# A change to a kernel

A Trainium2 kernel in Tile. Each change is traced through the code before it is run; then its result is given, and at the end why.

## The inputs

From the reference program:

~~~python
D_MODEL = 1024
BATCH = 1
SEQ = 1024
DEPTH = 1
GDN_HEADS = 4
GDN_HEAD_DIM = 128
GDN_WIDTH = GDN_HEADS * GDN_HEAD_DIM
GDN_CONV = 4
GDN_CHUNK = 64
NSA_Q_HEADS = 8
NSA_KV_HEADS = 2
NSA_HEAD_DIM = 64
NSA_WIDTH = NSA_Q_HEADS * NSA_HEAD_DIM
NSA_KV_WIDTH = NSA_KV_HEADS * NSA_HEAD_DIM
NSA_CMP_LEN = 32
NSA_CMP_STRIDE = 16
NSA_CMP_HIDDEN = 256
NSA_SEL_LEN = 64
NSA_TOPN = 16
NSA_WINDOW = 512
NSA_QBLOCK = 64
NSA_FORCE_SCORE = 1e4
NEG_INF = -1e30
MIX_WIDTH = GDN_WIDTH + NSA_WIDTH
IN_SIZES = (GDN_WIDTH, GDN_WIDTH, GDN_WIDTH, GDN_WIDTH, GDN_HEADS, GDN_HEADS,
            NSA_WIDTH, NSA_KV_WIDTH, NSA_KV_WIDTH, NSA_KV_WIDTH, NSA_KV_WIDTH,
            NSA_KV_WIDTH, NSA_KV_WIDTH, 3 * NSA_Q_HEADS)
IN_WIDTH = 4 * GDN_WIDTH + 2 * GDN_HEADS + NSA_WIDTH + 6 * NSA_KV_WIDTH + 3 * NSA_Q_HEADS
D_FF = 2816
LN_EPS = 1e-5
RMS_EPS = 1e-6
L2_EPS = 1e-6
DN_ALPHA = (2 * DEPTH) ** 0.25
DN_BETA = (8 * DEPTH) ** -0.25
~~~

The reference program's inputs, by name, type and shape:

~~~text
x: float32 [1, 1024, 1024]
ln1_g: float32 [1, 1024]
ln1_b: float32 [1, 1024]
ffn1_wg: float32 [1, 1024, 2816]
ffn1_wu: float32 [1, 1024, 2816]
ffn1_wd: float32 [1, 2816, 1024]
w_in: float32 [1, 1024, 3360]
gdn_conv_w: float32 [1, 4, 1536]
gdn_a_log: float32 [1, 4]
gdn_dt_bias: float32 [1, 4]
gdn_norm_w: float32 [1, 128]
nsa_cmp_pos_k: float32 [1, 32, 64]
nsa_cmp_pos_v: float32 [1, 32, 64]
nsa_cmp_k_w1: float32 [1, 2048, 256]
nsa_cmp_k_w2: float32 [1, 256, 64]
nsa_cmp_v_w1: float32 [1, 2048, 256]
nsa_cmp_v_w2: float32 [1, 256, 64]
w_out: float32 [1, 1024, 1024]
ln2_g: float32 [1, 1024]
ln2_b: float32 [1, 1024]
ffn2_wg: float32 [1, 1024, 2816]
ffn2_wu: float32 [1, 1024, 2816]
ffn2_wd: float32 [1, 2816, 1024]
ln3_g: float32 [1, 1024]
ln3_b: float32 [1, 1024]
~~~

## The kernel

This version passes the check below. Parts that the changes do not touch are left out, as marked.

~~~python
import itertools
import math
from contextlib import ExitStack
import concourse.bass as bass
import concourse.tile as tile
from concourse import mybir
from concourse._compat import with_exitstack
F32 = mybir.dt.float32
F32R = mybir.dt.float32r
BF16 = mybir.dt.bfloat16
U8 = mybir.dt.uint8
AF = mybir.ActivationFunctionType
ALU = mybir.AluOpType
AX = mybir.AxisListType
PSUM = bass.MemoryType.PSUM
P = 128
T = 1024
NT = T // P
D = 1024
ND = D // P
# ... lines 21 to 24 left out
GH = 4
HQ = 8
DH = 64
NC = (T - 32) // 16 + 1
# ... lines 29 to 34 stand in the diff
        self.dram = ctx.enter_context(tc.tile_pool(name="dram", bufs=1, space=bass.MemoryType.DRAM, reuse_waits="tile"))
        self.consts()
        self.big = ctx.enter_context(tc.tile_pool(name="big", bufs=1, reuse_waits="tile"))
    def consts(self):
        nc = self.nc
        c = self.ctx.enter_context(self.tc.tile_pool(name="const", bufs=1, reuse_waits="tile"))
        self.cpool = c
        warm = c.tile([P, 8], F32, name="mhalf", padded_shape=[P, 32])
        self.m_below = c.tile([P, P], BF16, name="m_below")
        self.ident = c.tile([P, P], F32, name="ident")
        nc.gpsimd.memset(self.ident, 0.0)
        nc.gpsimd.affine_select(self.ident, self.ident, pattern=[[-1, P]], compare_op=ALU.not_equal,
                                fill=1.0, base=0, channel_multiplier=1)
        def ramp(name, dtype, inside, fill, cmp, cm, step, t=None):
# ... lines 49 to 55 left out
        with self.tc.tile_pool(name="wps", bufs=1, space=PSUM, reuse_waits="tile") as wps:
            pt = wps.tile([P, P], F32, name="warm")
# ... lines 58 to 68 left out
    def scratch(self, name, shape, dtype=F32):
        if name in self.dbg:
            return self.dbg[name]
        return self.dram.tile(shape, dtype, name=name)
    def split(self, hi, lo, src, hi_eng="act", lo_eng=None):
        nc = self.nc
        if hi_eng == "act":
            nc.scalar.copy(hi, src)
        else:
            nc.vector.tensor_copy(hi, src)
        (lo_eng or nc.vector).tensor_tensor(lo, src, hi, op=ALU.subtract)
    def rsqrt(self, out, src, scale, eps):
        nc = self.nc
        nc.vector.tensor_scalar(out, src, scale, eps, op0=ALU.mult, op1=ALU.add)
# ... lines 83 to 89 stand in the diff
            pt = ps.tile([P, 4, P], F32, name="tp")
            for j in range(4):
                nc.tensor.transpose(pt[:, j, :], self.acc[half * 4 + j][:, kc * P:(kc + 1) * P], self.ident)
# ... lines 93 to 122 stand in the diff
                                     stop=(kc == ND - 1 and i == 2))
        return ps
    def hidden(self, wg, wu, hd, cols, halves, rows, extra):
        nc, tc = self.nc, self.tc
# ... lines 127 to 151 stand in the diff
                else:
                    g, b = cols
                    nc.scalar.activation(out, pt, AF.Identity, bias=b[:, 4 * kh + kc:4 * kh + kc + 1],
                                         scale=g[:, 4 * kh + kc:4 * kh + kc + 1])
                return out
            def put(n, kc, src):
                h, l = X[n, 0][kc], X[n, 1][kc]
                nc.scalar.copy(h, src)
# ... lines 160 to 169 stand in the diff
                    nc.sync.dma_start(raw[:, i * n:(i + 1) * n], src[:, i * n:(i + 1) * n])
                if parts == 1:
                    part(0)
# ... lines 173 to 179 stand in the diff
                    q = lambda i, j: raw[:, 4 * j:4 * j + 4, i * P:(i + 1) * P]
                    u.w11, u.w12, u.w21, u.w22 = q(0, 0), q(0, 1), q(1, 0), q(1, 1)
                    u.s, u.p, u.g, u.w = {}, {}, {}, {}
                    u.adder = nc.gpsimd
                def sum(u, n, a, b, o, e=None):
                    if n in u.s:
                        return
# ... lines 187 to 203 stand in the diff
                                             stop=(kc == 3 and i == 2))
                    return ps
                def do(u, n):
                    add, sub = ALU.add, ALU.subtract
                    if n == 1:
                        u.sum(1, u.w21, u.w22, add)
                        u.sum(2, u.s[1], u.w11, sub)
# ... lines 211 to 284 left out
            both = g, v
            v.gate, v.f = g, 0
            add, sub = ALU.add, ALU.subtract
            f11, f12 = [], aside()
# ... lines 289 to 291 left out
            with tc.manual_schedule(engines=engines):
# ... lines 293 to 297 left out
                with tc.high_priority():
                    for kc in range(4):
                        pt = chunk(0, kc, h0)
                        f11.append(ev())
                        if cols is not None:
                            take(0, kc, pt, f11[kc])
# ... lines 304 to 313 stand in the diff
                    for u in both:
                        u.sum(1, u.w21, u.w22, add, e)
                    for u in both:
                        u.sum(2, u.s[1], u.w11, sub, e)
                    for u in both:
                        u.sum(4, u.w12, u.s[2], sub, e)
                    for u in both:
                        u.sum(3, u.w11, u.w21, sub, e)
                if cols is None:
                    sums()
                g.p[1] = g.run(w1[0], "x11")
                if cols is None:
                    for kc in range(4):
                        put("x21", kc, chunk(1, kc, h0))
# ... lines 328 to 334 stand in the diff
                T = []
                for kc in range(4):
                    pt = chunk(0, kc, h1)
                    if cols is not None:
                        take(0, kc, pt, f12[kc])
                    T.append(ev())
                    tt(T[kc], pt if cols is None else f12[kc], f11[kc], op=sub)
                    if cols is None:
                        take(0, kc, pt, f12[kc])
                g.p[2] = g.run(w2[0], "x21")
                c22 = []
                for kc in range(4):
                    pt = chunk(1, kc, h1)
                    c22.append(pt if cols is None else take(1, kc, pt, ev()))
                    put("x22", kc, c22[kc])
# ... lines 350 to 356 stand in the diff
                    u.p[3] = u.run(w, "x22")
                def ready(n, src, vals, between=None):
                    w = [g.prep(src(g))]
                    for kc in range(4):
                        put(n, kc, vals[kc])
# ... lines 362 to 373 stand in the diff
                go(6, "t2", ready("t2", lambda u: u.s[2], T, lambda: t3(1)))
                t3(2)
                t3(3)
                room("t3", h1)
                w3 = ready("t3", lambda u: u.s[3], f12)
                f21 = [take(1, kc, chunk(1, kc, h0), ev()) for kc in range(4)]
                go(7, "t3", w3)
# ... lines 381 to 398 left out
                for u in both:
                    tt(u.a, u.a, u.p[7], op=add)
                for u in both:
                    h = ev()
                    tt(h, u.a, u.p[5], op=add)
                    u.done(1, 1, h)
                for u in both:
# ... lines 406 to 415 stand in the diff
                    for n in (1, 2, 6, 7, 5, 4, 3) if p == 1 else (1, 6, 2, 7, 5, 4, 3):
                        u.do(n)
# ... lines 418 to 424 stand in the diff
        NQ = NF // 2
        hd = self.scratch(name, [NQ, 7, P, 512])
        self.hidden(wg, wu, hd, cols, halves, rows, extra)
# ... lines 428 to 440 stand in the diff
            ready = resid(tp)
# ... lines 442 to 452 stand in the diff
                return raw(wd[(2 * p + i) * P:(2 * p + i + 1) * P, j * 512:j * 512 + 512])
            def right(n, p):
                if n == 1:
                    b11, b12 = b(p, 0, 0), b(p, 0, 1)
                    tt(tsum[p], b12, b11, op=ALU.subtract)
# ... lines 458 to 465 left out
                if n == 3:
                    b22 = b(p, 1, 1)
                    t3[p] = lp.tile([P, 512], F32, name="t3", tag=f"t3{p}")
                    tt(t3[p], b22, b(p, 0, 1), op=ALU.subtract)
                    return b22
                if n == 2:
                    b21 = b(p, 1, 0)
# ... lines 473 to 479 stand in the diff
                self.split(ah, al, raw(hd[p][{1: 0, 2: 1, 4: 2, 5: 3, 6: 4, 7: 5, 3: 6}[n]]))
                self.split(bh, bl, right(n, p))
                return ah, al, bh, bl
            def mul(ps, ops, t, start, stop):
                ah, al, bh, bl = ops
# ... lines 485 to 490 stand in the diff
                nc.vector.scalar_tensor_tensor(acc[t][:, cs], ps, k, acc[t][:, cs], op0=ALU.mult, op1=ALU.add)
            def half_stats(t, u):
                nc.vector.bn_stats(self.stats[:, t, u, :], acc[t][:, u * 512:u * 512 + 512])
            def rows_of(j):
                return range(4 * halves[j], 4 * halves[j] + 4)
# ... lines 496 to 500 left out
            def product(n, between=None):
                ps = banks()
                for p in range(NQ):
                    ops = operands(n, p)
                    for t in range(4):
                        mul(ps[t], ops, t, p == 0, p == NQ - 1)
                    if between is not None:
                        between(p)
                return ps
# ... lines 510 to 513 left out
            both = [lp.tile([P, 2, 512], F32, name="U", tag="y", bufs=4) for _ in range(2)]
            U = [both[t // 2][:, t % 2, :] for t in range(4)]
# ... lines 516 to 542 left out
            late = 6
# ... lines 544 to 556 left out
            if tail is None:
# ... lines 558 to 560 left out
                with tc.manual_schedule(engines={eng.DVE, eng.Activation, eng.Pool}):
                    last()
# ... lines 563 to 574 stand in the diff
        nc = self.nc
        t = sb.tile([P, D], F32, name=name, bufs=1)
        (q or nc.sync).dma_start(t, vec.partition_broadcast(P))
        if scale is not None:
            nc.scalar.mul(t, t, scale)
        return t
# ... lines 581 to 587 stand in the diff
            return out
        return finish
    def ln_feed(self, half, ps, sb, g, b):
        nc = self.nc
        def finish(kc, cs, pt):
            xt = sb.tile([P, 512], F32, name="xt", tag="silu")
            nc.scalar.activation(xt, pt, AF.Identity, bias=b[:, kc:kc + 1], scale=g[:, kc:kc + 1])
            self.split(self.xh[half][:, kc, :], self.xl[half][:, kc, :], xt, "act" if kc % 2 else "dve")
# ... lines 596 to 610 left out
    def ln_out(self, g, b, out, sb, eps):
        nc = self.nc
        gb, bb = self.bcast(sb, g, "gb", q=nc.gpsimd), self.bcast(sb, b, "bb", q=nc.gpsimd)
        def each(t):
            a = self.acc[t]
            y = sb.tile([P, D], F32, name="y", bufs=4)
            mv, rstd = self.ln_stats(a, self.stats[:, t], eps)
            nc.vector.scalar_tensor_tensor(y, a, mv[:, 0:1], gb, op0=ALU.subtract, op1=ALU.mult)
            for u in range(2):
                cs = slice(u * 512, u * 512 + 512)
# ... lines 621 to 641 stand in the diff
            nc.scalar.copy(xp[:, 3 + h * 512:3 + (h + 1) * 512], pp[h])
        c = sb.tile([P, T], F32, name="cv", bufs=3)
        nc.vector.tensor_scalar(c, xp[:, 0:T], cw[:, b:b + 1], None, op0=ALU.mult)
        for j in range(1, 4):
            nc.vector.scalar_tensor_tensor(c, xp[:, j:j + T], cw[:, j * 12 + b:j * 12 + b + 1], c,
                                           op0=ALU.mult, op1=ALU.add)
# ... lines 648 to 663 stand in the diff
            nc.scalar.mul(qh[:, h * 512:(h + 1) * 512], pp[h], DH ** -0.5)
            nc.vector.scalar_tensor_tensor(ql[:, h * 512:(h + 1) * 512], pp[h], DH ** -0.5, qh[:, h * 512:(h + 1) * 512].bitcast(F32),
                                           op0=ALU.mult, op1=ALU.subtract)
        for h in range(2):
# ... lines 668 to 675 stand in the diff
            self.split(kh[:, h * 512:(h + 1) * 512], kl[:, h * 512:(h + 1) * 512], pp[h])
# ... lines 677 to 690 stand in the diff
        nc.gpsimd.memset(B[:, :, T - 1:], 0.0)
        nc.sync.dma_start(B[0:DH, :, 0:T], src)
        nc.sync.dma_start(B[DH:P, :, 0:T - 1], src[:, :, 1:T])
        posT = self.rows_to_cols(sb, ps, pos.rearrange("(j u) d -> j (u d)", u=2), 16,
# ... lines 695 to 698 left out
        w2d = w2s.rearrange("p c u d -> p c (u d)")
        hid = sb.tile([P, 2, 2, DH], F32, name="hid")
# ... lines 701 to 707 stand in the diff
                                    op0=ALU.add)
            for c in range(2):
# ... lines 710 to 722 left out
            pk = ps.tile([P, 512], F32, name="pr")[:, :P]
# ... lines 724 to 727 left out
        else:
            nc.vector.memset(hid[:, :, :, NC:], 0.0)
            for head in range(2):
                pv = ps.tile([P, 512], F32, name="pr")[:DH, :P]
                for c in range(2):
# ... lines 733 to 739 stand in the diff
        parts = [self.acc_tile(i, [P, 3, n], F32R) for i in range(4)]
        rest = sb.tile([P, 2, 2, n], F32R, name="nwr", tag="cB", padded_shape=[P, 2, 2, 520], bufs=1)
# ... lines 742 to 748 stand in the diff
        for t in range(NT):
            ts = slice(t % 4 * P, t % 4 * P + P)
            xh, xl = self.xh[t // 4], self.xl[t // 4]
            pp = ps.tile([P, 512], F32, name="pr")
            for kc in range(ND):
                wh, wl = room[0][kc // 3][:, kc % 3, :], room[1][kc // 3][:, kc % 3, :]
                for i, (xs, ws) in enumerate(((xh, wh), (xh, wl), (xl, wh))):
                    nc.tensor.matmul(pp[:, :n], xs[:, kc, ts], ws, start=(kc == 0 and i == 0),
                                     stop=(kc == ND - 1 and i == 2))
            src = pp[:, :256].rearrange("p (b h d) -> p b h d", b=2, h=2)
# ... lines 759 to 765 stand in the diff
        self.zT = self.scratch("zT", [4, P, T])
        self.qd = self.scratch("qd", [HQ, P, T])
        self.kd = self.scratch("kd", [2, 2, P, T])
        self.cd = self.scratch("cd", [2, P, T])
        self.od = self.scratch("od", [GH, P, T])
        self.gts = self.mid.tile([P, NT, 32], F32, name="gts")
# ... lines 772 to 790 stand in the diff
                for b in range(4):
                    self.conv_block(8 + b)
                with tc.tile_pool(name="gc", bufs=1, reuse_waits="tile") as c1, tc.tile_pool(name="gb", bufs=2, reuse_waits="tile") as gb:
# ... lines 794 to 813 left out
    def attend(self, w_out):
        nc, tc = self.nc, self.tc
        eng = mybir.EngineType
        zd = self.scratch("zd", [T, D])
        acc = self.acc = {}
        with ExitStack() as st:
# ... lines 820 to 832 stand in the diff
                for kc in range(ND):
                    raw = zp.tile([P, D], F32, name="z")
                    nc.sync.dma_start(raw, w_out[kc * P:(kc + 1) * P, :])
                    for u in range(2):
                        cs = slice(u * 512, u * 512 + 512)
                        self.split(self.xh[u][:, kc, :], self.xl[u][:, kc, :], raw[:, cs], lo_eng=nc.gpsimd)
                        yield
            def tile_out(t):
# ... lines 841 to 844 left out
                z = zp.tile([P, D], F32, name="z")
# ... lines 846 to 850 left out
                if t:
# ... lines 852 to 858 stand in the diff
                add = None
                for u in range(2):
                    cs = slice(u * 512, u * 512 + 512)
                    pp = self.zps.tile([P, 512], F32, name="pr")
                    ks = list(range(GH, ND)) + list(range(GH))
                    for kc in ks:
                        for i, (a, w) in enumerate(((oh, self.xh), (oh, self.xl), (ol, self.xh))):
# ... lines 866 to 909 left out
            def run(units, rate):
                debt = 0.0
                for k, (need, unit, done) in enumerate(units):
                    while self.live + need > 4:
                        debt += rate
                        while debt >= 1:
                            debt -= 1
                            fill()
                        slot(None)
                    slot(unit)
                    debt += rate
                    while debt >= 1:
                        debt -= 1
                        fill()
                    if done:
                        done()
# ... lines 926 to 980 left out
    def first(self, x, wg, wu, wd, vecs):
        nc = self.nc
        self.slot = {t: t for t in range(NT)}
        self.acc = {t: self.acc_tile(t) for t in range(NT)}
        def rows(th, kh):
            cs = slice(kh * 512, kh * 512 + 512)
            for t in range(4 * th, 4 * th + 4):
# ... lines 988 to 994 stand in the diff
        def keep():
            for t in range(NT):
                nc.gpsimd.dma_start(zs[t * P:(t + 1) * P, :], self.acc[t])
        def resid(sb):
            ga, ba = self.bcast(sb, g, "ga", q=nc.gpsimd), self.bcast(sb, b, "ba", q=nc.gpsimd)
            def ready(t, cs):
                a = self.acc[t][:, cs]
                nc.gpsimd.dma_start(a, zs[t * P:(t + 1) * P, cs])
                nc.vector.tensor_tensor(a, a, ga[:, cs], op=ALU.mult)
                nc.vector.tensor_tensor(a, a, ba[:, cs], op=ALU.add)
            return ready
        self.ffn(wg, wu, wd, self.cols[2:4], (1, 0), lambda th, kh: None, keep, resid, "h2", tail)
    def bank(self):
        return self.pg.tile([P, GH, P], F32, name="ga", tag="tp")
    @staticmethod
    def col(t):
# ... lines 1011 to 1014 left out
    def gdn_couple(self, a_log, dt_bias):
        nc, tc, gts, c1 = self.nc, self.tc, self.gts, self.mid
        bank, col, row = self.bank, self.col, self.row
# ... lines 1018 to 1021 left out
        with tc.tile_pool(name="ga", bufs=2, reuse_waits="tile") as sb:
# ... lines 1023 to 1060 left out
            def couple(n):
# ... lines 1062 to 1092 left out
                pd = bank()
# ... lines 1094 to 1143 left out
    def gdn_run(self, c1, sb):
        nc, tc = self.nc, self.tc
        bank, col, row = self.bank, self.col, self.row
# ... lines 1147 to 1149 left out
        for b in (32, 64):
# ... lines 1151 to 1160 left out
            pt = bank()
# ... lines 1162 to 1164 left out
        def prepare(n):
# ... lines 1166 to 1181 left out
            for b in (32, 64):
                pw = bank()
# ... lines 1184 to 1207 left out
            pw = bank()
# ... lines 1209 to 1214 left out
        def step(n, qT, kt, bv, QK, Y, wT):
# ... lines 1216 to 1258 left out
            def store():
                pt = bank()
# ... lines 1261 to 1281 left out
        some = c1.tile([P, NT, HQ], F32, name="some")
        nc.gpsimd.memset(some, 1.0)
        nc.gpsimd.affine_select(some, some, pattern=[[P, NT], [0, HQ]], compare_op=ALU.is_ge, fill=0.0,
                                base=-31, channel_multiplier=1)
# ... lines 1286 to 1291 left out
    def nsa_keys(self, kv, br, half, tile):
        hd = slice(kv * DH, (kv + 1) * DH)
        src = self.kd[br, :, hd, half * 512:half * 512 + 512].rearrange("u d t -> d u t")
        for dst in range(2):
            self.nc.gpsimd.dma_start(tile[dst * DH:(dst + 1) * DH], src)
        self.KS[kv, br, half] = tile
    def nsa_tile(self, i, kv, o):
        nc, tc = self.nc, self.tc
        KS, V, KC, VC, mcmp, gate = self.KS, self.V, self.KC, self.VC, self.mcmp, self.gate
        G = HQ // 2
        sb, pp, psc, pst = self.nsb, self.npp, self.nps, self.npt
# ... lines 1303 to 1306 left out
        def gather(pr, c, keys, v, first, last, free):
            th, tl = [], []
            def turn():
                pt = pst.tile([P, G, P], F32, name="pt")
                for h in range(G):
                    nc.tensor.transpose(pt[:keys, h, :], pr()[:, h, c:c + keys], self.ident)
                th.append(sb.tile([P, 512], F32R, name="th"))
                tl.append(sb.tile([P, 512], F32R, name="tl"))
# ... lines 1315 to 1319 left out
            def add():
                if first:
                    po.append(self.npo.tile([P, 512], F32, name="po"))
# ... lines 1323 to 1331 left out
        def compressed():
            live = {}
            def unit(k):
# ... lines 1335 to 1343 left out
                pr = live["pr"] = pp.tile([P, G, DH], F32, name="pc", bufs=2)
# ... lines 1345 to 1347 left out
            def scale():
                pr = live["pr"]
# ... lines 1350 to 1356 left out
        def keyed(br, k0, masks, last):
# ... lines 1358 to 1361 left out
            def unit(k):
# ... lines 1363 to 1366 left out
                t0, t1 = cuts[j], cuts[j + 1]
# ... lines 1368 to 1370 left out
                    prs[j] = pp.tile([P, G, w], F32, name="pr", padded_shape=[P, G, 512], bufs=4)
# ... lines 1372 to 1415 left out
        def finish():
            ov = sb.tile([P, 2, 2, P], F32, name="ov")
            nc.scalar.copy(ov.rearrange("p a b c -> p (a b c)"), po[0])
            sw = sb.tile([P, 2, P], F32, name="sw", bufs=1)
            nc.sync.dma_start(sw[0:DH], ov[DH:P, :, 0, :])
            nc.sync.dma_start(sw[DH:P], ov[0:DH, :, 1, :])
            self.todo.append((self.clock + 4, lambda: swap(ov, sw)))
        def swap(ov, sw):
            for u in range(2):
                rows = slice(u * DH, (u + 1) * DH)
# ... lines 1426 to 1430 left out
def tile_hybrid_layer(ctx, tc, x, ln1_g, ln1_b, ffn1_wg, ffn1_wu, ffn1_wd, w_in, gdn_conv_w, gdn_a_log,
                      gdn_dt_bias, gdn_norm_w, nsa_cmp_pos_k, nsa_cmp_pos_v, nsa_cmp_k_w1, nsa_cmp_k_w2,
# ... lines 1433 to 1442 stand in the diff
    k.second(ffn2_wg[0], ffn2_wu[0], ffn2_wd[0], ln2_g[0], ln2_b[0],
             lambda sb, eps: k.ln_out(ln3_g[0], ln3_b[0], out[0], sb, eps))
_INS = ['x', 'ln1_g', 'ln1_b', 'ffn1_wg', 'ffn1_wu', 'ffn1_wd', 'w_in', 'gdn_conv_w', 'gdn_a_log',
        'gdn_dt_bias', 'gdn_norm_w', 'nsa_cmp_pos_k', 'nsa_cmp_pos_v', 'nsa_cmp_k_w1', 'nsa_cmp_k_w2',
        'nsa_cmp_v_w1', 'nsa_cmp_v_w2', 'w_out', 'ln2_g', 'ln2_b', 'ffn2_wg', 'ffn2_wu', 'ffn2_wd',
        'ln3_g', 'ln3_b']
_OUTS = [((1, 1024, 1024), 'float32')]
def kernel(**inputs):
# ... lines 1451 to 1457 left out
    for name in _INS:
        a = _np.ascontiguousarray(inputs[name])
        arrays[f"in_{name}_dram"] = a
        args.append(nc.dram_tensor(f"in_{name}_dram", a.shape, _mybir.dt.from_np(a.dtype), kind="ExternalInput").ap())
    for i, (shape, dtype) in enumerate(_OUTS):
        dt = _mybir.dt.from_np(_np.dtype(dtype))
        args.append(nc.dram_tensor(f"out_{i}_dram", shape, dt, kind="ExternalOutput").ap())
# ... lines 1465 to 1469 left out
~~~

## The check

Each version is built for the chip and then run in the instruction-level simulator with its race detector on. The run must end, and the outputs must be finite and agree with the reference within bounds. A version can fail by a data race, a semaphore race, a deadlock, NaN or inf, wrong values, a read of memory that it has not written, or a refusal by the build. The simulator fills memory that was never written with NaN and refuses most reads of bytes that still belong to an earlier tile. Tile gives a tile its slot at its first write; tiles of one tag take their slots in the order in which the code first writes them, while other ready work may be reordered; a deadlock over slots is found when the kernel is built.

## Change 1, to the kernel above

~~~diff
--- before.py
+++ after.py
@@ -29,6 +29,12 @@
 C_Z, C_B, C_NQ, C_KC, C_VC, C_KS, C_VS, C_KW, C_VW = 1536, 2048, 2056, 2568, 2696, 2824, 2952, 3080, 3208
 IN_W = 3360
 NEG = -1e30
+class Ring:
+    def __init__(self, *rooms):
+        self.rooms = itertools.cycle(rooms)
+    def tile(self, shape, dtype, name):
+        pool, tag = next(self.rooms)
+        return pool.tile(shape, dtype, name=name, tag=tag)
 class Layer:
     def __init__(self, ctx, tc, dbg=()):
         self.ctx, self.tc, self.nc, self.dbg = ctx, tc, tc.nc, dbg
@@ -83,7 +89,7 @@
         n = out.shape[1]
         nc.gpsimd.tensor_tensor(out, out, self.mhalf[:, :n], op=ALU.pow)
     def alloc_xT(self):
-        self.xh, self.xl = [[self.xp.tile([P, ND, 512], F32R, name=n, tag=f"{n}{u}") for u in range(2)] for n in ("xh", "xl")]
+        self.xh, self.xl = [[self.xp[2 * i + u].tile([P, ND, 512], F32R, name=n) for u in range(2)] for i, n in enumerate(("xh", "xl"))]
     def transpose_half(self, ps, half, finish):
         nc = self.nc
         for kc in range(ND):
@@ -93,30 +99,31 @@
             finish(kc, slice(half * 512, half * 512 + 512), pt.rearrange("p a b -> p (a b)"))
     def acc_tile(self, t, shape=None, dtype=F32):
         return self.big.tile(shape or [P, D], dtype, name="acc", tag=f"acc{t}")
-    def columns(self, sb, vecs):
-        nc, n = self.nc, len(vecs)
-        raw = sb.tile([P, 512], F32, name="ev")[:n * ND, :P]
-        for i, v in enumerate(vecs):
-            nc.sync.dma_start(raw[i * ND:(i + 1) * ND, :], v.rearrange("(k p) -> k p", p=P))
-        self.cols = [self.cpool.tile([P, ND], F32, name=f"lnv{i}") for i in range(n)]
-        def finish(ps):
-            pp = ps.tile([P, 512], F32, name="bk")
-            nc.tensor.transpose(pp[:, :n * ND], raw, self.ident[:n * ND, :n * ND])
-            for i, c in enumerate(self.cols):
-                nc.vector.tensor_copy(c, pp[:, i * ND:(i + 1) * ND])
+    def columns(self, raw, vecs):
+        nc, n = self.nc, 0
+        raw = raw[:, :P]
+        for v in vecs:
+            nc.sync.dma_start(raw[n:n + v.shape[0]], v)
+            n += v.shape[0]
+        c = self.cpool.tile([P, n], F32, name="cols", padded_shape=[P, -(-n // 8) * 8])
+        self.cols = [c[:, i * ND:(i + 1) * ND] for i in range(4)]
+        self.cw, self.nw = c[:, 4 * ND:n - 1], c[:, n - 1:n]
+        def finish(pp):
+            nc.tensor.transpose(pp[:, :n], raw[:n], self.ident[:n, :n])
+            nc.vector.tensor_copy(c, pp[:, :n])
         return finish
-    def weights(self, pool, w, col):
+    def weights(self, w, col):
         nc = self.nc
-        raw = pool.tile([P, ND, P], F32, name="wraw", bufs=3)
+        raw = self.raws.tile([P, ND, P], F32, "wraw")
         nc.sync.dma_start(raw, w[:, col:col + P].rearrange("(k p) f -> p k f", p=P))
-        wh = pool.tile([P, ND, P], F32R, name="wh")
-        wl = pool.tile([P, ND, P], F32R, name="wl")
+        wh = self.his.tile([P, ND, P], F32R, "wh")
+        wl = self.los.tile([P, ND, P], F32R, "wl")
         self.split(wh, wl, raw)
         return wh, wl
-    def product(self, pool, name, wh, wl):
+    def product(self, pool, name, wh, wl, halves=range(2), ps=None):
         nc, xh, xl = self.nc, self.xh, self.xl
-        ps = [pool.tile([P, 512], F32, name=name) for _ in range(2)]
-        for half in range(2):
+        ps = ps or [pool.tile([P, 512], F32, name=name) for _ in range(2)]
+        for half in halves:
             for kc in range(ND):
                 for i, (ws, xs) in enumerate(((wh, xh), (wh, xl), (wl, xh))):
                     nc.tensor.matmul(ps[half], ws[:, kc, :], xs[half][:, kc, :], start=(kc == 0 and i == 0),
@@ -127,25 +134,35 @@
         eng = mybir.EngineType
         h0, h1 = halves
         with ExitStack() as st:
-            xp = st.enter_context(tc.tile_pool(name="fx", bufs=1, reuse_waits="tile"))
-            sp = st.enter_context(tc.tile_pool(name="fs", bufs=8, reuse_waits="tile"))
-            xq = st.enter_context(tc.tile_pool(name="fy", bufs=1, reuse_waits="tile"))
-            wp = st.enter_context(tc.tile_pool(name="fw", bufs=3, reuse_waits="tile"))
-            ep = st.enter_context(tc.tile_pool(name="fe", bufs=12, reuse_waits="tile"))
-            op = st.enter_context(tc.tile_pool(name="fo", bufs=7, reuse_waits="tile"))
-            ps = st.enter_context(tc.tile_pool(name="fps", bufs=8, space=PSUM, reuse_waits="tile"))
+            def pool(n, **kw):
+                return st.enter_context(tc.tile_pool(name=n, reuse_waits="tile", **kw))
+            xp = {n: pool("f" + n, bufs=1) for n in ("t2", "t1", "x22")}
+            sp = pool("fs", bufs=8)
+            xp.update({n: pool("f" + n, bufs=1) for n in ("x11", "x21")})
+            wring = Ring(*[(pool(f"fw{i}", bufs=1), "wraw") for i in range(3)])
+            na, nb = (12, 8) if cols is None else (9, 6)
+            ep = [pool("fea", bufs=na)]
+            if cols is not None:
+                ep.append(pool("feb", bufs=12 - na))
+            op = pool("fo", bufs=7)
+            bp = [pool("fpa", bufs=nb, space=PSUM)]
+            if cols is not None:
+                bp.append(pool("fpb", bufs=8 - nb, space=PSUM))
+            late = {"ev": itertools.repeat(0), "bk": itertools.repeat(0)}
             X = {}
             tt = nc.vector.tensor_tensor
-            def ev():
-                return ep.tile([P, 512], F32, name="ev")
-            def bank():
-                return ps.tile([P, 512], F32, name="bk")
+            def ev(k=None, shape=[P, 512], dtype=F32):
+                k = next(late["ev"]) if k is None else min(k, len(ep) - 1)
+                return ep[k].tile(shape, dtype, name="ev")
+            def bank(k=None):
+                k = next(late["bk"]) if k is None else min(k, len(bp) - 1)
+                return bp[k].tile([P, 512], F32, name="bk")
             def chunk(kh, kc, th):
-                pt = ps.tile([P, 4, P], F32, name="bk")
+                pt = bank()
                 for j in range(4):
-                    nc.tensor.transpose(pt[:, j, :], self.acc[th * 4 + j][:, (4 * kh + kc) * P:(4 * kh + kc + 1) * P],
-                                        self.ident)
-                return pt.rearrange("p a b -> p (a b)")
+                    nc.tensor.transpose(pt[:, j * P:(j + 1) * P],
+                                        self.acc[th * 4 + j][:, (4 * kh + kc) * P:(4 * kh + kc + 1) * P], self.ident)
+                return pt
             def take(kh, kc, pt, out):
                 if cols is None:
                     nc.scalar.copy(out, pt)
@@ -160,10 +177,10 @@
                 tt(l, src, h.bitcast(F32), op=ALU.subtract)
             for n in ("t2", "t1", "x22", "x11", "x21"):
                 for u in range(2):
-                    t = (xq if n in ("x11", "x21") else xp).tile([P, 4, 512], F32R, name=f"{n}{u}")
+                    t = xp[n].tile([P, 4, 512], F32R, name=f"{n}{u}")
                     X[n, u] = [t[:, kc, :] for kc in range(4)]
             def load(w, p, parts=1):
-                raw = wp.tile([P, ND, 2 * P], F32, name="wraw")
+                raw = wring.tile([P, ND, 2 * P], F32, "wraw")
                 src = w[:, 2 * p * P:2 * (p + 1) * P].rearrange("(k p) f -> p k f", p=P)
                 n = ND // parts
                 def part(i):
@@ -173,7 +190,7 @@
                     return raw
                 return raw, part
             def aside():
-                t = wp.tile([P, 4, 512], F32, name="xf", tag="wraw")
+                t = wring.tile([P, 4, 512], F32, "xf")
                 return [t[:, kc, :] for kc in range(4)]
             class Unit:
                 def __init__(u, raw):
@@ -187,17 +204,16 @@
                     t = sp.tile([P, 4, P], F32, name="st")
                     (e or u.adder).tensor_tensor(t, a, b, op=o)
                     u.s[n] = t
-                def prep(u, src):
-                    h = op.tile([P, 4, P], F32R, name="wh")
-                    l = op.tile([P, 4, P], F32R, name="wl")
+                def prep(u, src, early=False):
+                    h, l = [ev(0, [P, 4, P], F32R) if early else op.tile([P, 4, P], F32R, name=n) for n in ("wh", "wl")]
                     nc.scalar.copy(h, src)
                     nc.vector.tensor_tensor(l, src, h.bitcast(F32), op=ALU.subtract)
                     return h, l
                 def mul(u, src, x):
                     return u.run(u.w.pop(x) if x in u.w else u.prep(src), x)
-                def run(u, hl, x):
+                def run(u, hl, x, k=None):
                     h, l = hl
-                    ps = bank()
+                    ps = bank(k)
                     for kc in range(4):
                         for i, (w, v) in enumerate(((h, X[x, 0]), (h, X[x, 1]), (l, X[x, 0]))):
                             nc.tensor.matmul(ps, w[:, kc, :], v[kc], start=(kc == 0 and i == 0),
@@ -304,10 +320,11 @@
                         put("x11", kc, pt if cols is None else f11[kc])
                         c11.append(pt)
                     if cols is not None:
+                        w1 = [u.prep(u.w11, True) for u in both]
                         for kc in range(4):
-                            put("x21", kc, take(1, kc, chunk(1, kc, h0), ev()))
-                w1 = [u.prep(u.w11) for u in both]
+                            put("x21", kc, take(1, kc, chunk(1, kc, h0), f12[kc]))
                 if cols is None:
+                    w1 = [u.prep(u.w11) for u in both]
                     for kc in range(4):
                         take(0, kc, c11[kc], f11[kc])
                 def sums(e=None):
@@ -328,7 +345,7 @@
                 v.p[1] = v.run(w1[1], "x11")
                 w2 = [u.prep(u.w12) for u in both]
                 for u in both:
-                    u.a = ev()
+                    u.a = ev(1)
                     nc.scalar.copy(u.a, u.p[1])
                 if cols is not None:
                     sums(nc.vector)
@@ -350,7 +367,7 @@
                 v.p[2] = v.run(w2[1], "x21")
                 w4 = [u.prep(u.s[4]) for u in both]
                 for u in both:
-                    h = ev()
+                    h = ev(1)
                     tt(h, u.a, u.p[2], op=add)
                     u.done(0, 0, h)
                 for u, w in zip(both, w4):
@@ -362,12 +379,12 @@
                     if between is not None:
                         between()
                     return w + [v.prep(src(v))]
-                def go(i, n, w):
+                def go(i, n, w, k=None):
                     for u, x in zip(both, w):
-                        u.p[i] = u.run(x, n)
+                        u.p[i] = u.run(x, n, k)
                 def t3(kc):
                     tt(f12[kc], c22[kc], f12[kc], op=sub)
-                go(5, "t1", ready("t1", lambda u: u.s[1], T))
+                go(5, "t1", ready("t1", lambda u: u.s[1], T), 1)
                 for kc in range(4):
                     tt(T[kc], c22[kc], T[kc], op=sub)
                 t3(0)
@@ -406,10 +423,12 @@
                     tt(u.a, u.a, u.p[4], op=sub)
                     u.done(1, 0, u.a)
             quarters = v.quarters
+            if cols is not None:
+                late = {n: itertools.cycle((0, 0, 0, 1)) for n in late}
             for p in range(1, NF // 2):
                 g, v = nxt if p == 1 else (Gate(load(wg, p)), Up(load(wu, p)))
                 v.gate, v.f = g, 2 * p
-                finish = extra(ep) if cols is None and p == 2 else None
+                finish = extra(ev()) if cols is None and p == 2 else None
                 if p == 1:
                     g.adder = v.adder = nc.vector
                 for u in (g, v):
@@ -418,7 +437,7 @@
                     if u is g and p == 1:
                         quarters()
                 if finish is not None:
-                    finish(ps)
+                    finish(bank())
                 v.quarters()
     def ffn(self, wg, wu, wd, cols, halves, rows, extra, resid, name, tail=None):
         nc, tc = self.nc, self.tc
@@ -428,13 +447,16 @@
         with ExitStack() as st:
             def pool(n, **kw):
                 return st.enter_context(tc.tile_pool(name=n, reuse_waits="tile", **kw))
-            ea = pool("da", bufs=1)
-            tp = self.vecs = pool("dt", bufs=1)
-            rp = pool("dr", bufs=1)
-            eb = pool("db", bufs=1)
-            lp = self.late = pool("dl", bufs=1)
-            pd = pool("pd", bufs=8, space=PSUM)
-            where = {r: ea if r in "EFGH" else eb for r in "EFGHACDB"}
+            where = {}
+            for n in ("EF", "GH"):
+                where[n[0]] = where[n[1]] = pool("d" + n, bufs=1)
+            tp, tq = pool("dt", bufs=1), pool("du", bufs=1)
+            ra, rb = pool("dra", bufs=1), pool("drb", bufs=1)
+            rring = Ring(*[(ra if i < 8 else rb, f"raw{i}") for i in range(12)])
+            for n in "ACDB":
+                where[n] = pool("d" + n, bufs=1)
+            lp, sp = pool("dl", bufs=1), pool("ds", bufs=1)
+            pds = itertools.cycle([pool(f"pd{i}", bufs=4, space=PSUM) for i in range(2)])
             acc = self.acc = {}
             c, eps = 0.5 / ALPHA, LN_EPS / ALPHA ** 2
             tt = nc.vector.tensor_tensor
@@ -442,11 +464,10 @@
             tsum, t3 = {}, {}
             for p in (10, 9, 8, 0, 1, 2, 3, 4, 5, 6, 7):
                 pad = 0 if p < 10 else 512 if tail is not None else 2560
-                tsum[p] = tp.tile([P, 512], F32, name="T", tag=f"T{p}", padded_shape=[P, 512 + pad])
-            self.stats = lp.tile([P, NT, 2, 6], F32, name="dst")
-            count = itertools.count()
+                tsum[p] = (tp if p > 7 else tq).tile([P, 512], F32, name="T", tag=f"T{p}", padded_shape=[P, 512 + pad])
+            self.stats = sp.tile([P, NT, 2, 6], F32, name="dst")
             def raw(src):
-                t = rp.tile([P, 512], F32, name="raw", tag=f"raw{next(count) % 12}")
+                t = rring.tile([P, 512], F32, "raw")
                 nc.sync.dma_start(t, src)
                 return t
             def b(p, i, j):
@@ -473,7 +494,7 @@
                     tt(tsum[p], tsum[p], b21, op=ALU.subtract)
                     return b21
                 return t3[p] if n == 7 else tsum[p]
-            slots = iter("EFABCDGH" + "ABCDGEFH" * 9)
+            slots = iter("EFBACDGH" + "ABCDGEFH" * 9)
             def operands(n, p):
                 r = next(slots)
                 ah, al, bh, bl = [where[r].tile([P, 512], F32R, name=k, tag=r + k) for k in ("ah", "al", "bh", "bl")]
@@ -485,6 +506,7 @@
                 for i, (a, w) in enumerate(((ah, bh), (ah, bl), (al, bh))):
                     nc.tensor.matmul(ps, a[:, t * P:(t + 1) * P], w, start=start and i == 0, stop=stop and i == 2)
             def banks():
+                pd = next(pds)
                 return [pd.tile([P, 512], F32, name="dn") for t in range(4)]
             def add(t, u, ps, k=c):
                 cs = slice(u * 512, u * 512 + 512)
@@ -563,12 +585,12 @@
     def ln_stats(self, src, st=None, eps=LN_EPS):
         nc, c = self.nc, self.cpool
         if st is None:
-            st = c.tile([P, 2, 6], F32, name="bnst", bufs=4)
+            st = c.tile([P, 2, 6], F32, name="bnst", bufs=2)
             for j in range(2):
                 nc.vector.bn_stats(st[:, j, :], src[:, j * 512:(j + 1) * 512])
-        mv = c.tile([P, 2], F32, name="mv", bufs=4)
+        mv = c.tile([P, 2], F32, name="mv", bufs=3)
         nc.vector.bn_aggr(mv, st)
-        rstd = c.tile([P, 1], F32, name="rstd", bufs=4)
+        rstd = c.tile([P, 1], F32, name="rstd", bufs=3)
         self.rsqrt(rstd, mv[:, 1:2], 1.0, eps)
         return mv, rstd
     def bcast(self, sb, vec, name, scale=None, q=None):
@@ -581,7 +603,7 @@
     def ln_rows(self, a, st=None, eps=LN_EPS):
         nc = self.nc
         mv, rstd = self.ln_stats(a, st, eps)
-        nmr = self.cpool.tile([P, 1], F32, name="nmr", bufs=4)
+        nmr = self.cpool.tile([P, 1], F32, name="nmr", bufs=3)
         nc.vector.scalar_tensor_tensor(nmr, mv[:, 0:1], -1.0, rstd, op0=ALU.mult, op1=ALU.mult)
         def finish(out=a):
             nc.gpsimd.tensor_scalar(out, a, rstd, nmr, op0=ALU.mult, op1=ALU.add)
@@ -621,21 +643,18 @@
                 nc.vector.scalar_tensor_tensor(y[:, cs], y[:, cs], rstd, bb[:, cs], op0=ALU.mult, op1=ALU.add)
                 nc.sync.dma_start(out[t * P:(t + 1) * P, cs], y[:, cs])
         return each
-    def rows_to_cols(self, sb, ps, src, n, name, keep=None):
+    def rows_to_cols(self, sb, ps, src, n, name):
         nc = self.nc
         raw = sb.tile([n, P], F32, name="r2c", padded_shape=[P, P])
         nc.sync.dma_start(raw, src)
         pp = ps.tile([P, 512], F32, name="pr")
         nc.tensor.transpose(pp[:, :n], raw, self.ident[:n, :n])
-        if keep is None:
-            t = sb.tile([P, n], F32, name=name, bufs=1, padded_shape=[P, -(-n // 32) * 32])
-        else:
-            t = keep
+        t = sb.tile([P, n], F32, name=name, bufs=1, padded_shape=[P, -(-n // 32) * 32])
         nc.vector.tensor_copy(t, pp[:, :n])
         return t
-    def conv_block(self, b, w=None):
-        nc, wp, ps, sb, cw = self.nc, self.wp, self.ps, self.sb, self.cw
-        pp = self.product(ps, "pr", *(w or self.weights(wp, self.w_in, b * P)))
+    def conv_block(self, b, pp=None):
+        nc, ps, sb, cw = self.nc, self.ps, self.sb, self.cw
+        pp = pp or self.product(ps, "pr", *self.weights(self.w_in, b * P))
         xp = sb.tile([P, T + 3], F32, name="xp", padded_shape=[P, T + 64])
         nc.vector.memset(xp[:, 0:3], 0.0)
         for h in range(2):
@@ -648,16 +667,16 @@
         nc.scalar.activation(c, c, AF.Silu)
         nc.sync.dma_start(self.qkvT[b], c)
     def z_block(self, b):
-        nc, wp, ps, sb = self.nc, self.wp, self.ps, self.sb
-        pp = self.product(ps, "pr", *self.weights(wp, self.w_in, C_Z + b * P))
+        nc, ps, sb = self.nc, self.ps, self.sb
+        pp = self.product(ps, "pr", *self.weights(self.w_in, C_Z + b * P))
         z = sb.tile([P, T], F32, name="z", tag="cv", bufs=3)
         for h in range(2):
             nc.scalar.activation(z[:, h * 512:(h + 1) * 512], pp[h], AF.Silu)
         nc.scalar.mul(z, z, self.nw)
         nc.scalar.dma_start(self.zT[b], z)
     def q_block(self, b):
-        nc, wp, ps, sb, w_in = self.nc, self.wp, self.ps, self.sb, self.w_in
-        pp = self.product(ps, "pr", *self.weights(wp, w_in, C_NQ + b * P))
+        nc, ps, sb, w_in = self.nc, self.ps, self.sb, self.w_in
+        pp = self.product(ps, "pr", *self.weights(w_in, C_NQ + b * P))
         qh = sb.tile([P, T], F32R, name="kh", tag="cv", bufs=3)
         ql = sb.tile([P, T], F32R, name="kl", tag="cv", bufs=3)
         for h in range(2):
@@ -668,8 +687,8 @@
             for u, q in enumerate((qh, ql)):
                 nc.sync.dma_start(self.qd[2 * b + h, u * DH:(u + 1) * DH, :], q[h * DH:(h + 1) * DH, :].bitcast(F32))
     def k_block(self, br, col):
-        nc, wp, ps, sb, w_in = self.nc, self.wp, self.ps, self.sb, self.w_in
-        pp = self.product(ps, "pr", *self.weights(wp, w_in, col))
+        nc, ps, sb, w_in = self.nc, self.ps, self.sb, self.w_in
+        pp = self.product(ps, "pr", *self.weights(w_in, col))
         kh = sb.tile([P, T], F32R, name="kh", tag="cv", bufs=3)
         kl = sb.tile([P, T], F32R, name="kl", tag="cv", bufs=3)
         for h in range(2):
@@ -677,14 +696,14 @@
         for i, kk in enumerate((kh, kl)):
             nc.sync.dma_start(self.kd[br, i], kk.bitcast(F32))
     def c_block(self, i, col):
-        nc, wp, ps, sb, w_in = self.nc, self.wp, self.ps, self.sb, self.w_in
-        pp = self.product(ps, "pr", *self.weights(wp, w_in, col))
+        nc, ps, sb, w_in = self.nc, self.ps, self.sb, self.w_in
+        pp = self.product(ps, "pr", *self.weights(w_in, col))
         kv = sb.tile([P, T], F32, name="kv", tag="cv", bufs=3)
         for h in range(2):
             nc.scalar.copy(kv[:, h * 512:(h + 1) * 512], pp[h])
         nc.sync.dma_start(self.cd[i], kv)
     def cmp_mlp(self, i, pos, w1, w2, is_v):
-        nc, wp, ps, sb, w_in = self.nc, self.wp, self.ps, self.sb, self.w_in
+        nc, ps, sb, w_in = self.nc, self.ps, self.sb, self.w_in
         KC, VC = self.KC, self.VC
         B = sb.tile([P, 2, T + 16], F32, name="cB", bufs=1)
         src = self.cd[i].rearrange("(h d) t -> d h t", h=2)
@@ -701,7 +720,7 @@
         ph = [ps.tile([P, 512], F32, name="pr")[:, :P] for _ in range(2)]
         for j in range(16):
             if j % 4 == 0:
-                w = wp.tile([P, 4, 256], F32, name="w1", tag="wraw", bufs=3)
+                w = self.raws.tile([P, 4, 256], F32, "w1")
                 nc.sync.dma_start(w, w1[j * P:(j + 4) * P, :].rearrange("(j p) f -> p j f", p=P))
             xj = sb.tile([P, 2, DH], F32, name="xj", bufs=3)
             nc.vector.tensor_scalar(xj, B[:, :, 2 * j:2 * j + 16 * (DH - 1) + 1:16], posT[:, j:j + 1], None,
@@ -733,7 +752,7 @@
                     nc.tensor.matmul(pv, hid[:, c, head, :], w2d[:, c], start=(c == 0), stop=(c == 1))
                 self.split(VC[:, head, 0, :], VC[:, head, 1, :], pv[:, :DH])
     def nat_block(self):
-        nc, wp, ps, sb, w_in = self.nc, self.wp, self.ps, self.sb, self.w_in
+        nc, ps, sb, w_in = self.nc, self.ps, self.sb, self.w_in
         gts = self.gts
         self.V = [self.acc_tile(4 + i, [P, 2, 2, 2, 2, DH], F32R) for i in range(4)]
         n = 288
@@ -742,7 +761,7 @@
         room = [[parts[2 * u][:], parts[2 * u + 1][:], rest[:, u]] for u in range(2)]
         for dst, col, w in ((0, C_VS, P), (P, C_VW, P), (256, C_VW + P, 24), (280, C_B, 8)):
             cs = slice(dst, dst + w)
-            raw = wp.tile([P, ND, P], F32, name="nraw", tag="wraw", bufs=3)
+            raw = self.raws.tile([P, ND, P], F32, "nraw")
             nc.sync.dma_start(raw[:, :, :w], w_in[:, col:col + w].rearrange("(k p) f -> p k f", p=P))
             for i, ks in enumerate((slice(0, 3), slice(3, 6), slice(6, 8))):
                 self.split(room[0][i][:, :, cs], room[1][i][:, :, cs], raw[:, ks, :w])
@@ -759,7 +778,7 @@
             v = self.V[t // 2][:, t % 2]
             self.split(v[:, :, :, 0, :], v[:, :, :, 1, :], src)
             nc.vector.tensor_copy(gts[:, t, :], pp[:, 256:288])
-    def project(self, ln_g, ln_b, w_in, conv_w, norm_w, a_log, dt_bias, pos_k, pos_v, k_w1, k_w2, v_w1, v_w2, outer):
+    def project(self, ln_g, ln_b, w_in, a_log, dt_bias, pos_k, pos_v, k_w1, k_w2, v_w1, v_w2, outer):
         tc = self.tc
         self.w_in = w_in
         self.qkvT = self.scratch("qkvT", [12, P, T])
@@ -772,19 +791,21 @@
         self.KC = self.mid.tile([P, 2, 2, DH], F32R, name="KC")
         self.VC = self.mid.tile([DH, 2, 2, DH], F32R, name="VC")
         with ExitStack() as st:
-            self.wp = st.enter_context(tc.tile_pool(name="pw", bufs=2, reuse_waits="tile"))
+            p1, p2 = [st.enter_context(tc.tile_pool(name=f"pw{i}", bufs=1, reuse_waits="tile")) for i in range(2)]
+            self.raws, self.his, self.los = Ring((p1, "r0"), (p1, "r1"), (p2, "r2")), Ring((p1, "h0"), (p2, "h1")), Ring((p1, "l0"), (p2, "l1"))
             self.sb = st.enter_context(tc.tile_pool(name="psb", bufs=1, reuse_waits="tile"))
             with ExitStack() as ps:
                 self.ps = ps.enter_context(tc.tile_pool(name="pps", bufs=4, space=PSUM, reuse_waits="tile"))
                 self.pg = ps.enter_context(tc.tile_pool(name="gps", bufs=4, space=PSUM, reuse_waits="tile"))
-                cols = self.mid.tile([P, 64], F32, name="cw")
-                self.cw = self.rows_to_cols(self.sb, self.ps, conv_w.rearrange("j (b p) -> (j b) p", p=P), 48, "cw", cols[:, :48])
-                self.nw = self.rows_to_cols(self.sb, self.ps, norm_w.rearrange("(o p) -> o p", o=1), 1, "nw", cols[:, 48:49])
-                w = self.weights(self.wp, w_in, 4 * P)
+                ws = [self.weights(w_in, 4 * P)]
                 with tc.tile_pool(name="ln", bufs=4, reuse_waits="tile") as lsb:
                     scale = self.ln_first(lsb, self.pg, ln_g, ln_b)
+                    ws.append(self.weights(w_in, 5 * P))
+                    pps = [self.product(self.ps, "pr", *w, halves=(0,)) for w in ws]
+                    for w, pp in zip(ws, pps):
+                        self.product(self.ps, "pr", *w, halves=(1,), ps=pp)
                     for t, b in enumerate((4, 5, 6, 7, 0, 1, 2, 3)):
-                        self.conv_block(b, w if b == 4 else None)
+                        self.conv_block(b, pps[t] if t < 2 else None)
                         scale(t)
                 self.nat_block()
                 self.gdn_couple(a_log, dt_bias)
@@ -820,13 +841,13 @@
             self.nsb = st.enter_context(tc.tile_pool(name="nsb", bufs=2, reuse_waits="tile"))
             self.nqs = st.enter_context(tc.tile_pool(name="nqs", bufs=2, reuse_waits="tile"))
             self.npp = st.enter_context(tc.tile_pool(name="np", bufs=1, reuse_waits="tile"))
+            self.nc1 = st.enter_context(tc.tile_pool(name="nc", bufs=1, reuse_waits="tile"))
             op = st.enter_context(tc.tile_pool(name="op", bufs=2, reuse_waits="tile"))
             zp = st.enter_context(tc.tile_pool(name="zp", bufs=3, reuse_waits="tile"))
-            self.nc1 = st.enter_context(tc.tile_pool(name="nc", bufs=1, reuse_waits="tile"))
             self.npo = st.enter_context(tc.tile_pool(name="npo", bufs=1, space=PSUM, reuse_waits="tile"))
-            self.zps = st.enter_context(tc.tile_pool(name="zps", bufs=2, space=PSUM, reuse_waits="tile"))
             self.nps = st.enter_context(tc.tile_pool(name="nps", bufs=3, space=PSUM, reuse_waits="tile"))
             self.npt = st.enter_context(tc.tile_pool(name="npt", bufs=2, space=PSUM, reuse_waits="tile"))
+            self.zps = st.enter_context(tc.tile_pool(name="zps", bufs=2, space=PSUM, reuse_waits="tile"))
             oT, fin = {}, {}
             def load_w():
                 self.alloc_xT()
@@ -852,7 +873,8 @@
                     oh = op.tile([P, ND, P], F32R, name="oh", bufs=1)
                     ol = op.tile([P, ND, P], F32R, name="ol", bufs=1)
                 else:
-                    oh, ol = [self.npp.tile([P, ND, P], F32R, name=n, tag="pr", bufs=4, padded_shape=[P, 2 * ND, P]) for n in ("oh", "ol")]
+                    oh = op.tile([P, ND, P], F32R, name="oh", tag="o", bufs=3)
+                    ol = zp.tile([P, ND, P], F32R, name="ol", tag="z")
                 for ks in (slice(GH, ND), slice(0, GH)):
                     self.split(oh[:, ks], ol[:, ks], o[:, ks])
                     yield
@@ -988,7 +1010,7 @@
                 nc.sync.dma_start(self.acc[t][:, cs], x[t * P:(t + 1) * P, cs])
         def resid(sb):
             return lambda t, cs: nc.gpsimd.dma_start(self.acc[t][:, cs], x[t * P:(t + 1) * P, cs])
-        self.ffn(wg, wu, wd, None, (0, 1), rows, lambda sb: self.columns(sb, vecs), resid, "h1")
+        self.ffn(wg, wu, wd, None, (0, 1), rows, lambda raw: self.columns(raw, vecs), resid, "h1")
     def second(self, wg, wu, wd, g, b, tail):
         nc = self.nc
         zs = self.scratch("zs", [T, D])
@@ -1433,10 +1455,15 @@
                       nsa_cmp_v_w1, nsa_cmp_v_w2, w_out, ln2_g, ln2_b, ffn2_wg, ffn2_wu, ffn2_wd, ln3_g,
                       ln3_b, out):
     k = Layer(ctx, tc)
-    k.first(x[0], ffn1_wg[0], ffn1_wu[0], ffn1_wd[0], (ln1_g[0], ln1_b[0], ln2_g[0], ln2_b[0]))
-    with tc.tile_pool(name="xT", bufs=1, reuse_waits="tile") as k.xp, tc.tile_pool(name="mid", bufs=1, reuse_waits="tile") as k.mid:
+    vecs = [v[0].rearrange("(k p) -> k p", p=P) for v in (ln1_g, ln1_b, ln2_g, ln2_b)]
+    vecs += [gdn_conv_w[0, j].rearrange("(b p) -> b p", p=P) for j in range(4)]
+    vecs.append(gdn_norm_w[0].rearrange("(o p) -> o p", o=1))
+    k.first(x[0], ffn1_wg[0], ffn1_wu[0], ffn1_wd[0], vecs)
+    with ExitStack() as st:
+        k.xp = [st.enter_context(tc.tile_pool(name=f"xT{i}", bufs=1, reuse_waits="tile")) for i in range(4)]
+        k.mid = st.enter_context(tc.tile_pool(name="mid", bufs=1, reuse_waits="tile"))
         with ExitStack() as outer:
-            k.project(ln1_g[0], ln1_b[0], w_in[0], gdn_conv_w[0], gdn_norm_w[0], gdn_a_log[0], gdn_dt_bias[0],
+            k.project(ln1_g[0], ln1_b[0], w_in[0], gdn_a_log[0], gdn_dt_bias[0],
                       nsa_cmp_pos_k[0], nsa_cmp_pos_v[0], nsa_cmp_k_w1[0], nsa_cmp_k_w2[0], nsa_cmp_v_w1[0],
                       nsa_cmp_v_w2[0], outer)
             k.attend(w_out[0])
~~~

### Trace

1. The hunks, in order.
   - A new `Ring` class cycles over (pool, tag) rooms.
   - `alloc_xT` takes four pools `self.xp[2*i+u]`.
   - `columns` packs nine vectors into one tile `c`. `weights` uses rings, and `product` gains `halves` and `ps`.
   - `hidden` splits `fx`/`fy` into one pool per operand and `fw` into three pools. For the second layer `ev` splits 9+3 and `bk` 6+2. `prep` gains `early`, and `x21` is staged through `f12`.
   - `ffn` splits the operand, T and raw pools, uses two PSUM pools of 4, and changes the `slots` order.
   - `ln_stats` and `ln_rows` get fewer buffers. `rows_to_cols` loses `keep`. The block functions drop `wp`.
   - `project` runs two products ahead, half by half.
   - `attend` reorders pools and moves the `oh`/`ol` of the else branch.
   - The entry function builds `vecs` and opens the four xT pools.

2. `columns` shapes. `vecs` holds four [8,128], four [12,128] and one [1,128], so n = 32 + 48 + 1 = 81. `raw[n:n + v.shape[0]]` fills rows 0..7, 8..15, and so on up to 80, with no gap. The transpose reads `raw[:81]` with `ident[:81, :81]` and writes `pp[:, :81]`, all in range. Is every column of `c` that is read also written? `nc.vector.tensor_copy(c, pp[:, :n])` writes all 81 columns, and `padded_shape` 88 is only reservation.

3. Meaning of the columns. `self.cols[i]` is 8i..8i+7, the order ln1_g, ln1_b, ln2_g, ln2_b; `self.cols[2:4]` is still ln2. `self.cw = c[:, 32:80]` and `conv_block` reads `cw[:, j * 12 + b]`; row 32 + 12j + b holds block b of tap j. `self.nw` is column 80, and norm_w is last. The old layout `"j (b p) -> (j b) p"` gave the same index. Closed.

4. Who provides `raw` and the bank? `extra(ev())` at p == 2 gives a [128,512] tile, sliced to `[:, :P]`, and `finish(bank())` a PSUM tile. `cols is None` there, so `ep` and `bp` have one pool each. `late` stays `repeat(0)`, so the index is 0. The 12 and 8 buffers are as before, and each DMA and the transpose are ordered through the tile. `c` lives in `cpool`, open to the end. Closed.

5. Index logic of `ev` and `bank` in layer two. `min(k, len(ep) - 1)` gives 1 for k = 1 with two pools and 0 with one. `late` is rebound inside `hidden` after p = 0, and the closures see the new dict. The cycle 0,0,0,1 puts 9 of each 12 tiles in pool 0 and 3 in pool 1, and 6 and 2 of each 8 banks. Any run of 12 evs, or 8 banks, that fitted the single pool fits this one.

6. `ev` slots at p = 0, layer two. Pool `fea` has 9. `f11` takes 4 and `w1` with `early` takes 2 units × 2 = 4, giving 8. `T[0]` is the ninth. `T[1]` needs a release: the `w1` tiles end with `g.run(w1[0], "x11")` and `v.run(w1[1], "x11")`, both written earlier. `T` 4 plus `c22` 4 is 8 with one spare. `f21` comes after `t3(3)`, the last printed read of `c22`, and after `T` was put into `t2`. No cycle.

7. Pool `feb` has 3: `u.a` for g and v, then `h = ev(1)`. Is the g `h` still held when the v `h` is wanted? If `done` kept the gate's own tile until `v.done`, there would be four live tiles on three slots, and neither `u.a` is free before `done(1, 0, u.a)`. The body of `done` is left out, so this stays open. If `done` releases `h` (for instance by writing the gate value elsewhere), the v `h` simply follows it. The printed lines show no hold.

8. Banks at p = 0. `go(5, "t1", ..., 1)` puts the two p5 in `fpb`, whose 2 slots match. In `fpa`, p3 (2) and p6 (2) plus one chunk bank in flight is 5. The `f21` chunks are emptied by `take` on ScalarE. Then p7 makes 6. The old pool at the same point held 2+2+2 plus p5, 8 of 8, so the split has the same total room. Closed.

9. `x21` through `f12`. `take(1, kc, chunk(1, kc, h0), f12[kc])` writes `f12[kc]`, and `put` reads it on ScalarE and VectorE. The later `take(0, kc, pt, f12[kc])` overwrites it with the h1 data. Is the old value needed after that? The h0 value of block 1 is recomputed as `f21`. The write after read is on one tile, which Tile orders. Dtype and shape agree. Closed.

10. `wring` gives strict rotation: g, v, then `f12`, then the next g in room 0 and next v in room 1, and p = 2 starts in room 2. Printed uses of `f12` end with `ready("t3", ..., f12)`, before the p = 2 load. Each is [P,8,256] or [P,4,512], 8 KiB. The next-unit loads are in left-out lines. Nothing printed holds room 0 or 1 beyond its unit's sums and its `prep` of `u.w12`.

11. `ffn`. `slots` has 8 + 72 = 80 letters and 7 × 11 = 77 are taken. Every letter is in `where`: E, F, G, H, A, C, D, B. First block "EFBACDGH" holds each letter once, so a reuse meets only a finished operand set. `pds` alternates, so product n+2 waits for product n's four banks. Two products in flight still fit in 8. `rring` gives 12 distinct tags, 8 in `dra` and 4 in `drb`. `tsum` p = 10, 9, 8 go to `tp` and the rest to `tq`. `resid(tp)` still has its pool.

12. Removed names: `self.vecs`, `self.late`, the single `pd`, `self.wp`, `keep`. Printed lines show no remaining reader. Some ranges are left out, so nothing is claimed about them.

13. `ln_stats` with `bnst` 2 and `mv`, `rstd`, `nmr` 3. In `ln_out`, `each(t)` consumes its `mv` and `rstd` at once. In `ln_rows`, `finish` may be delayed; four delayed finishes on three `rstd` slots would not fit. The caller's lines are left out, so this too stays open.

14. `project`. `ws` has two weight pairs in `h0/l0` and `h1/l1`, both held through the four half-products. `ps` has 4 banks: a0, a1, b0, b1, first written in the order a0, b0, a1, b1, with no fifth before `conv_block(4, pps[0])`. `pg` holds the transposes, separate from `ps`. Blocks 4 and 5 take `pps[0]` and `pps[1]`, matching columns 4P and 5P. With `halves=(0,)` and then `(1,)`, each bank still gets `start` at kc 0 and `stop` at kc 7, and each group has its own bank. The Trainium skill's PSUM page says a first matmul clears written bits over its own bank only. Closed.

15. `alloc_xT` makes `xh` from pools 0 and 1 and `xl` from 2 and 3, one 16 KiB tile each. The second call in `attend` reuses the same tag and waits for release as before. The pools are opened before `mid` and closed after it.

16. `attend`. `oh` takes tag "o" with `bufs=3` and `ol` takes tag "z" of `zp`, 4 KiB like `z`. Neither operand touches PSUM. The PSUM pools sum to 1 + 3 + 2 + 2 = 8 banks. The tile of tag "o" itself is in left-out lines; the printed lines give no conflict.

17. Space in `hidden`: operands 80, sums 16, raw 24, ev 24, weights 28 KiB, the same totals as before, only divided. Const grows by one 352-byte tile and loses four 32-byte tiles and several statistics buffers.

18. Weighing. No printed line yields a wrong index, an unwritten read or an unordered access. What is left is slot deadlock: the three `feb` tiles in step 7 first, then the statistics buffers in step 13. Both hang on unseen bodies. The riskiest new access is the early `w1` in the nine-slot pool, closed by `g.run(w1[0], "x11")` preceding `T.append(ev())`. The forecast is a pass.

Verdict before the run: it passes the check (chance of passing: 73 in 100).

### Result

The version deadlocked.

~~~text
DeadlockException: Deadlock detected!
Tile wraw_15004 (needed by I-15005, InstDMACopy from kernel.py::187) is waiting for a slot of tag 'wraw' (without tag= or offset=, a tile's tag is its name) of pool 'fw0' (bufs=1); all of that tag's slots are held by wraw_14504.
Tile wraw_15006 (needed by I-15007, InstDMACopy from kernel.py::187) is waiting for a slot of tag 'wraw' (without tag= or offset=, a tile's tag is its name) of pool 'fw1' (bufs=1); all of that tag's slots are held by wraw_14505.
Tile wraw_15342 (needed by I-15343, InstDMACopy from kernel.py::187) is waiting for a slot of tag 'wraw' (without tag= or offset=, a tile's tag is its name) of pool 'fw2' (bufs=1); all of that tag's slots are held by xf_14518.
Tile ev_14756 (needed by I-14757, InstTensorTensor from kernel.py::371) is waiting for a slot of tag 'ev' (without tag= or offset=, a tile's tag is its name) of pool 'feb' (bufs=3); all of that tag's slots are held by ev_14631, ev_14633, ev_14753.
If the tiles on a line above must be live at the same time, raise bufs= for their tag or give some of them another tag.
  line 1492, in kernel: with _tile.TileContext(nc) as tc:
~~~

## Trying a fix

Step 7 found this fault: `feb` (bufs=3) holds `ev_14631` and `ev_14633`, likely the two `u.a`, and `ev_14753`, the gate's `h`, while line 371 wants `ev_14756`, the up unit's `h`. A repair can place one `h` in step 6's spare `fea` slot, leaving sizes alone.

~~~diff
--- before.py
+++ after.py
@@ -368,5 +368,5 @@
                 w4 = [u.prep(u.s[4]) for u in both]
                 for u in both:
-                    h = ev(1)
+                    h = ev(0 if u is g else 1)
                     tt(h, u.a, u.p[2], op=add)
                     u.done(0, 0, h)
~~~

`feb` then holds two `u.a` and the up unit's `h`, three of three; `fea` holds four `T`, four `c22` and the gate's `h`, nine of nine. Space and banks do not change, and with one pool both indices are 0. The risk is later: `T`, `f21` and two more `h` from `ev()` would be ten on nine slots, if the left-out lines keep them live together. The three `wraw` waits should go with the first fault. Chance of passing: 66 in 100.

The patched version passed the check.

The run confirms that one `h` in `fea` ends the deadlock and that the three `wraw` waits go with it; the patched version was not run on a chip. It cures the fault for the check and adds no order beyond the slots. It gives up `fea`'s spare slot at that point. The ten-on-nine case in the forecast was a guess at left-out lines, and the build found no such deadlock.

## Why change 1 failed

A free slot in one pool cannot serve a request that names the other. The rule comes from the code's `ep[k].tile(...)` and from the message, which counts slots per tag and pool. Before the change one pool of 12 held exactly the live set: two `u.a`, four `T`, four `c22` and two `h`. There was then only one pool to draw from.

On a chip. The build stops while the instructions are being ordered, so no program exists and nothing reaches a chip.

The trace in hindsight. Step 7 did the right count and then leaned the wrong way with "The printed lines show no hold". `v.gate, v.f = g, 0`, which hands the gate to the up unit, argued for a hold. The body of `done` is left out, so the hold is read from the message, which lists `ev_14753` as held, and from the patch that passed.

Step 5 was false: "Any run of 12 evs, or 8 banks, that fitted the single pool fits this one". A request names its pool by index, so free slots in one do not help the other, and at p = 0 the default index is not even cycled. Step 6 found the spare ninth slot in `fea`, but the trace did not connect it with step 7.

Step 18 ranked the `feb` doubt first and still forecast a pass. The second doubt, step 13's three `rstd` slots, stands unchanged in the patched version and is no fault there.

To carry over. When one tile pool is split in two with the same total, count the tiles live at once in each part at every fixed assignment, and count each tile as held until its last use. Where the lines of that use are not shown, as for the gate value here, do not take it as released.
